# A change to a kernel

A Trainium2 kernel in raw Bass. Each change is traced through the code before it is run; then its result is given, and at the end why.

## The inputs

From the reference program:

~~~python
D_MODEL = 1024
BATCH = 1
SEQ = 512
DEPTH = 1
PLE_DIM = 256
D_MIX = D_MODEL
CONV_WIDTH = D_MIX // 2
CONV_HEADS = 8
POOL_WIDTH = D_MIX - CONV_WIDTH
POOL_WINDOWS = (2, 4, 8, 16)
POOL_GROUP = POOL_WIDTH // len(POOL_WINDOWS)
IN_PROJ_WIDTH = 3 * CONV_WIDTH + POOL_WIDTH
CONV_K = 3
PEER_HEADS = 8
PEER_QDIM = 256
PEER_HALF = PEER_QDIM // 2
N_KEYS = 128
N_EXPERTS = N_KEYS * N_KEYS
PEER_TOPK = 16
TOKEN_BLOCK = 128
EPS = 1e-6
DEPTH_2 = 2
CTX_LEN = 256
GRID_W = 64
N_MIXERS = 3
ROPE_BASE = 10000.0
BLOCK = 128
A_HEADS = 16
A_KV_HEADS = 4
A_GROUP = A_HEADS // A_KV_HEADS
A_HEAD_DIM = D_MODEL // A_HEADS
A_WIDTH = A_HEADS * A_HEAD_DIM
A_KV_WIDTH = A_KV_HEADS * A_HEAD_DIM
A_IN = 2 * A_WIDTH + 2 * A_KV_WIDTH
WINDOW = 128
B_HEADS = 16
B_NOPE = 64
B_ROPE = 32
B_V = 64
B_Q_LORA = D_MODEL // 2
B_KV_LORA = D_MODEL // 4
B_WIDTH = B_HEADS * B_V
B_IN = B_Q_LORA + B_KV_LORA + B_ROPE + B_WIDTH
C_INNER = 2 * D_MODEL
C_HEAD_DIM = 64
C_HEADS = C_INNER // C_HEAD_DIM
def setup_inputs(seed=0):
    out = dict(first_inputs(seed))
    for name, value in second_inputs(seed + 1).items():
        if name != "x":
            out[name + "_2"] = value
    return out
def setup_inputs(seed=0):
    import zlib
    import numpy as np
    out = dict(_drawn_inputs(seed))
    spreads = {}
    factors = {'g_ple': 7.696,
     'ctx_2': 3.675,
     'ada_b_2': 7.697,
     'norm_g_2': 8.0,
     'a_sink_2': 8.0,
     'b_q_norm_2': 8.0,
     'b_w_uq_2': 3.58,
     'b_kv_norm_2': 8.0}
    for name, (base, spread) in spreads.items():
        noise = np.random.default_rng([zlib.crc32(name.encode()), seed]).standard_normal(out[name].shape)
        drawn = base * np.exp(spread * noise) if base else spread * noise
        out[name] = __import__('jax').numpy.asarray(drawn.astype(out[name].dtype))
    for name, factor in factors.items():
        out[name] = (out[name] * factor).astype(out[name].dtype)
    return out
~~~

## The kernel

This version passes the check below. Parts that the changes do not touch are left out, as marked.

~~~python
import math
from collections import Counter
import numpy as np
import concourse.bass as bass
from concourse import mybir
from concourse.alu_op_type import AluOpType as ALU
F32 = mybir.dt.float32
F32R = mybir.dt.float32r
U32 = mybir.dt.uint32
AF = mybir.ActivationFunctionType
AX = mybir.AxisListType
P = 128
T = 512
# ... lines 14 to 16 left out
D = 1024
KC = D // P
EPS = 1e-6
POOL_WINDOWS = (2, 4, 8, 16)
PAD = max(POOL_WINDOWS) // 2
HEADS, TOPK, KEYS = 8, 16, 128
ENTRIES = HEADS * TOPK
RING = 4
# ... lines 25 to 28 left out
PICKED = 64
# ... lines 30 to 34 left out
QUAD = 4
# ... lines 36 to 40 left out
SBUF_AT = 16512
UNITS = dict(w_in=16, w_o=8, w_q=16, up=KEYS, down=KEYS, ple=8, a_k=2, a_v=2, a_gate=8, a_q=8, a_out=8,
             b_q=4, b_kv=2, b_kr=1, b_gate=8, b_out=8)
VECTORS = dict(g_mix=8, g_ffn=8, g_ple=8, g_final=8, conv_w=12, pool_scale=4,
               ada_b=48, norm_g=16, final_g=8, sink=16, q_norm=4, kv_norm=2)
CONSTANTS = dict(ident=P, rot_a=P, rot_b=P, iota=P, twice=PICKED, mask=3 * P, cos_a=T, sin_a=T, cos_b=T, sin_b=T)
def columns(parts):
    at, out = 0, {}
    for name, n in parts.items():
        out[name] = (at, n)
        at += n
    return out, at
VEC, N_VEC = columns(VECTORS)
CON, N_CON = columns(CONSTANTS)
# ... lines 55 to 60 stand in the diff
SPLIT_NORMS = ("mix", "ffn", "ple", "a_x", "a_ctx", "b_x", "b_ctx")
class Signals:
    def __init__(self, nc, known):
        self.nc, self.known = nc, known
# ... lines 65 to 69 left out
    def tick(self, name, key, by=1):
        assert (name, key) not in self.value, (name, key)
        self.count[name] += by
        self.value[name, key] = self.count[name]
        return self.sem(name), by
    def at(self, name, key):
        value = self.known[name, key] if self.known else 1
        return self.sem(name), value
def write(nc, d, known):
    s = Signals(nc, known)
    tick, at = s.tick, s.at
    nc.alloc_sbuf_tensor("fence", [P, 92 * T], F32)
    arena = nc.alloc_sbuf_tensor_at("arena", [P, 92 * T], F32, offset=SBUF_AT)
    def area(first, *shape):
        flat = arena[:, first * T:first * T + math.prod(shape)]
        if len(shape) == 2:
            return flat.rearrange("p (a b) -> p a b", b=shape[1])
# ... lines 87 to 92 stand in the diff
    slots = [area(2 * i, KC, P) for i in range(RING)]
    h = area(16, KC, T)
    xn = area(24, KC, T)
    xh, xl = rounded("x_high", 48, KC, T), rounded("x_low", 56, KC, T)
    ch, cl = rounded("ctx_high", 24, KC, C), rounded("ctx_low", 28, KC, C)
    hh, hl = rounded("hidden_high", 38, DOWN_RING, N), rounded("hidden_low", 41, DOWN_RING, N)
    wh = [rounded(f"weights{i}_high", 64 + 4 * i, KC, P) for i in range(2)]
    wl = [rounded(f"weights{i}_low", 66 + 4 * i, KC, P) for i in range(2)]
    vec = nc.alloc_sbuf_tensor("vec", [P, N_VEC], F32)
    con = nc.alloc_sbuf_tensor("con", [P, N_CON], F32)
    ones = nc.alloc_sbuf_tensor("ones", [P, P], F32)
    eps = nc.alloc_sbuf_tensor("eps", [P, 1], F32)
# ... lines 105 to 107 left out
    small = nc.alloc_sbuf_tensor("small", [P, 16, 8], F32)
    far_sink = nc.alloc_sbuf_tensor("far_sink", [P, 16], F32)
    psum = nc.alloc_psum_tensor("psum", [P, 8 * T], F32)
    bank = [psum[:, b * T:(b + 1) * T] for b in range(8)]
    def V(name, col=0):
        first = VEC[name][0] + col
        return vec[:, first:first + 1]
# ... lines 115 to 125 stand in the diff
    idx = [area(82, NT, ENTRIES), area(83, NT, ENTRIES)]
    gate = area(84, NT, ENTRIES)
    qf = [area(24, T), area(25, T)]
# ... lines 129 to 132 left out
    misc = arena[:, 78 * T:80 * T]
# ... lines 134 to 151 left out
    cond = area(12, 2, D)
    spent = area(89, D)
    x_rows = area(89, D)
    rows = [area(first, D) for first in (14, 72, 74, 80)]
    choice = arena[:, 85 * T:86 * T]
# ... lines 157 to 161 left out
    ple_w, emb = area(76, 2, KC, P), area(86, 2, T)
    sig = [area(46, T), area(47, T)]
    ctx, hc = area(32, KC, C), area(36, KC, C)
# ... lines 165 to 172 stand in the diff
    prob = [columns_at(first * T, 641) for first in (36, 38, 46, 90)]
    local_t = [[area(48, 4 * 3 * P), area(54, 4 * 3 * P)], [area(25, 4 * 3 * P), area(60, 4 * 3 * P)]]
    far_t = [[area(51, 2, TC), area(57, 2, TC)], [area(28, 2, TC), area(68, 2, TC)]]
# ... lines 176 to 189 left out
    b_prob = [columns_at(44 * T, TC), columns_at(44 * T + TC, TC), columns_at(60 * T, TC)]
# ... lines 191 to 193 left out
    norm_src = {"mix": h, "ffn": h, "ple": h, "final": h, "a_x": h, "b_x": h, "out": h, "a_ctx": ctx, "b_ctx": ctx,
                "b_cq": cq, "b_ckv_x": ckv[:, :, 0:T], "b_ckv_ctx": ckv[:, :, T:TC]}
    norm_dst = norm_src | {"mix": xn, "ffn": xn, "ple": xn, "a_x": xn, "b_x": xn, "out": xn, "a_ctx": hc, "b_ctx": hc}
    def gain_of(name, c):
        of = {"mix": "g_mix", "ffn": "g_ffn", "ple": "g_ple", "final": "g_final", "out": "final_g", "b_cq": "q_norm",
              "b_ckv_x": "kv_norm", "b_ckv_ctx": "kv_norm"}
        if name in of:
            return V(of[name], c)
        layer, j = "ab".index(name[0]), int(name.endswith("ctx"))
        return ada[:, layer, 1, c, j:j + 1]
    def shift_of(name, c):
        if name in ("mix", "ffn", "ple"):
# ... lines 206 to 208 left out
    def norm_parts(name):
        return (ch, cl) if name.endswith("ctx") else (xh, xl)
# ... lines 211 to 220 left out
    def quads_before(n):
        return min(QUADS, n * QUADS // (KEYS - UNDER_ROUTER - LAST_UPS))
    ADA_AT = {}
# ... lines 224 to 229 stand in the diff
    FIRST_V = PICKS - len(ROWS_AT) + 4
    for e in range(FIRST_V - 4):
        ROWS_AT["down", e] = len(ROWS_AT)
# ... lines 233 to 235 left out
    def a_tiles(t):
        if t >= NT:
            return T, [4, 5]
# ... lines 239 to 246 stand in the diff
            for c in range(chunks):
# ... lines 248 to 261 stand in the diff
            for k in range(KC):
                PE.matmul(bank[b][:, 0:N], wh[u % 2][:, k, :], xh[:, k, PICKED:T], start=k == 0, stop=False)
# ... lines 264 to 296 stand in the diff
            if n < 4:
                PE.wait_ge(*at("mixed_in", 4 + n))
# ... lines 299 to 304 stand in the diff
                                    K("ident"))
            last.then_inc(*tick("x_turned", half))
        def up_unit(i):
            if i >= 4:
                PE.wait_ge(*at("gelued", i - 4))
            elif i == 0:
                PE.wait_ge(*at("rooted", "ffn"))
            elif i >= 2:
                PE.wait_ge(*at("x_rows", i - 2))
            on_rest(unit("up", i), 4 + i % 4)
        for head in range(HEADS):
            up_unit(head * UNDER_HEAD)
            for i in range(2):
# ... lines 318 to 321 left out
                elif head:
                    PE.wait_ge(*at("found", (head - 1, i)))
                for t in range(NT):
                    last = PE.matmul(bank[i][:, t * KEYS:(t + 1) * KEYS], qf[i][:, t * P:(t + 1) * P],
                                     sub_keys[:, head * 2 + i, :], start=True, stop=True)
# ... lines 327 to 375 left out
        for n in range(KC):
# ... lines 377 to 379 left out
            elif n == 0:
                PE.wait_ge(*at("rooted", "ple"))
# ... lines 382 to 388 left out
        PE.wait_ge(*at("rooted", "final"))
# ... lines 390 to 392 left out
        def rope(key, dst, b, rows, rot):
            PE.matmul(bank[b][0:rows, 0:T], rot, dst[0:rows, 0:T], start=True, stop=True).then_inc(
                *tick("rotated", key))
        for p in range(2):
            if p == 0:
                PE.wait_ge(*at("rooted", "a_ctx"))
# ... lines 399 to 445 left out
        def a_scores(j):
# ... lines 447 to 459 left out
            if t < NT:
                first = tiles[0]
# ... lines 462 to 538 left out
        for n in range(4):
            if n == 0:
                PE.wait_ge(*at("rooted", "b_ctx"))
# ... lines 542 to 552 left out
        for n in range(KC):
            if n == 0:
                PE.wait_ge(*at("rooted", "b_ckv_ctx"))
# ... lines 556 to 569 left out
        def project(pair, step):
            w = pair % 2
            if step == 0:
                PE.wait_ge(*at(f"pair{w}_loaded", pair))
# ... lines 574 to 600 left out
        def b_scores(j):
            pair, half, t = b_job(j)
            qs = qh[pair % 2][head_rows[half], half, t * P:(t + 1) * P]
            ks = kh[pair % 2][head_rows[half], half, :]
# ... lines 605 to 613 left out
            PE.matmul(SC[j % 2][:, T:TC], qs, ks[:, T:TC], start=True, stop=True).then_inc(*tick("scored", ("b", j)))
# ... lines 615 to 624 left out
        for step in range(6):
# ... lines 626 to 641 left out
        for n in range(KC):
# ... lines 643 to 645 left out
            elif n == 0:
                PE.wait_ge(*at("exped", ("b", B_JOBS - 1)))
                PE.wait_ge(*at("prob_t", ("b", B_JOBS - 1)))
            elif n == 3:
                PE.wait_ge(*at("b_gated", 7))
            on_x(unit("b_out", n), b, parts="b_go" if n == 0 else None)
# ... lines 652 to 659 stand in the diff
                return
            ACT.wait_ge(*at(f"slot{u % RING}_loaded", u))
            if u >= 2:
                ACT.wait_ge(*at("unit", u - 2))
            ACT.activation(wh[u % 2], slots[u % RING], AF.Copy).then_inc(*tick("weights_high", u))
# ... lines 665 to 676 stand in the diff
            if name in SPLIT_NORMS:
                for c in range(chunks):
                    high = norm_parts(name)[0][:, c, :]
                    ACT.wait_ge(*at("normed", (name, c)))
                    if shift_of(name, c) is None:
                        ACT.activation(high, norm_dst[name][:, c, :], AF.Copy).then_inc(*tick("high", (name, c)))
                    else:
                        ACT.activation(high, norm_dst[name][:, c, :], AF.Identity, bias=shift_of(name, c)).then_inc(
# ... lines 685 to 714 stand in the diff
            u = unit("w_q", n)
            high_weights(u + 1)
            if n % 2 == 0:
                ACT.wait_ge(*at("unit", u))
                ACT.activation(q[:, n, :], bank[n % 4], AF.Copy).then_inc(*tick("q_a", n))
        def up_unit(i):
            u = unit("up", i)
            high_weights(u + 1)
# ... lines 723 to 729 left out
        for half in range(2):
            ACT.wait_ge(*at("x_turned", half))
            ACT.activation(x_rows[0:PICKED, half * T:(half + 1) * T], bank[6 + half][0:PICKED, :], AF.Copy).then_inc(
                *tick("x_rows", half))
        for head in range(HEADS):
            for i in range(2):
                if head:
                    ACT.wait_ge(*at("keyed", (head - 1, i)))
                ACT.activation(qf[i], q[:, head * 2 + i, :], AF.Copy).then_inc(*tick("qf", (head, i)))
# ... lines 739 to 744 left out
        def stage_gates(i):
# ... lines 746 to 749 left out
            ACT.activation(stage[half % 2][:, :, where * QUAD:(where + 1) * QUAD],
                           bank[i % 4].rearrange("p (j k) -> p k j", j=QUAD), AF.Copy).then_inc(*tick("staged", i))
        up_unit(UNDER_ROUTER)
        for a in range(3):
            ACT.wait_ge(*at("turned", a))
            ACT.activation(entry[a], bank[a], AF.Copy).then_inc(*tick("entered", a))
# ... lines 756 to 759 left out
        def hidden_high(e):
# ... lines 761 to 763 left out
            ACT.activation(hh[:, e % DOWN_RING, :], hidden[:, e % HID_RING, :], AF.Copy).then_inc(
# ... lines 765 to 788 left out
        for p in range(2):
# ... lines 790 to 792 left out
            ACT.activation(kt[:, p, 0:T], bank[2 * p], AF.Copy).then_inc(*tick("kt", p))
            ACT.wait_ge(*at("unit", u))
            ACT.activation(kt[:, p, T:TC], bank[2 * p + 1][:, 0:C], AF.Copy).then_inc(*tick("kt_ctx", p))
        for p in range(2):
            high_weights(unit("a_v", p) + 1)
            for half, (t0, nt) in enumerate(((0, 4), (4, 2))):
                ACT.wait_ge(*at(("unit_x", "unit")[half], unit("a_v", p)))
                ACT.activation(vt[:, t0:t0 + nt, p * P:(p + 1) * P],
                               bank[half][:, 0:nt * P].rearrange("p (t v) -> p t v", v=P), AF.Copy).then_inc(
                                   *tick("vt", (p, half)))
        for n in range(KC):
# ... lines 804 to 806 left out
            ACT.activation(a_go[:, n, 0:T], bank[b], AF.Silu).then_inc(*tick("a_silu", (n, 0)))
            ACT.wait_ge(*at("unit", u))
            ACT.activation(a_go[:, n, T:TC], bank[b + 1][:, 0:C], AF.Silu).then_inc(*tick("a_silu", (n, 1)))
        for i in range(8):
# ... lines 811 to 813 left out
            ACT.activation(qr[i][:, 0:T], bank[b], AF.Copy).then_inc(*tick("qr", (i, 0)))
            ACT.wait_ge(*at("unit", u))
            ACT.activation(qr[i][:, T:TC], bank[b + 1][:, 0:C], AF.Copy).then_inc(*tick("qr", (i, 1)))
        ACT.activation(mask_r[:, 3 * P:4 * P], K("ident"), AF.Copy)
        ACT.activation(mask_r[:, 0:3 * P], K("mask"), AF.Copy).then_inc(*tick("mask_r", 0))
# ... lines 819 to 827 left out
        def a_turn(j):
# ... lines 829 to 836 left out
            if near:
                first = tiles[0] * 2 * P + (t + 1) * P
# ... lines 839 to 866 left out
        for n in range(4):
# ... lines 868 to 870 left out
            ACT.activation(cq[:, n, :], bank[n], AF.Copy).then_inc(*tick("cq", n))
        for n in range(2):
# ... lines 873 to 875 left out
            ACT.activation(ckv[:, n, 0:T], bank[4 + 2 * n], AF.Copy).then_inc(*tick("ckv", (n, 0)))
            ACT.wait_ge(*at("unit", u))
            ACT.activation(ckv[:, n, T:TC], bank[5 + 2 * n][:, 0:C], AF.Copy).then_inc(*tick("ckv", (n, 1)))
# ... lines 879 to 884 left out
        ACT.activation(kh[0][0:96, 0, T:TC], bank[1][0:96, 0:C], AF.Copy).then_inc(*tick("kr", 0))
        ACT.activation(kh[0][0:96, 1, T:TC], bank[1][0:96, 0:C], AF.Copy).then_inc(*tick("kr", 1))
# ... lines 887 to 892 left out
        for n in range(KC):
# ... lines 894 to 897 left out
            ACT.activation(b_go[:, n, :], bank[n], AF.Silu).then_inc(*tick("b_silu", n))
        for n in range(2 * (TC // P)):
            t, half = divmod(n, 2)
            ACT.wait_ge(*at("v_up", n))
            ACT.activation(vp[:, t, half * T:(half + 1) * T], bank[n % 8], AF.Copy).then_inc(*tick("vp", n))
        def project(pair, step):
            k, q = kh[pair % 2], qh[pair % 2]
            if step < 2:
# ... lines 906 to 910 left out
                ACT.activation(k[64:P, 1, cols], bank[7][64:P, 0:n], AF.Copy).then_inc(*tick("k_head", (pair, step)))
            elif step % 2 == 0:
                i = step // 2 - 1
                ACT.wait_ge(*at("q_up", (pair, i)))
                ACT.activation(q[head_rows[i], i, :], bank[7][head_rows[i], :], AF.Copy).then_inc(*tick("qh", (pair, i)))
        def b_exponents(j):
            exponents("b", j, b_prob, 0, TC, B_SCALE, j - PROBS)
        def b_turn(j):
# ... lines 919 to 923 left out
            ACT.activation(b_probt[head % 2][:, :, t * P:(t + 1) * P],
                           PT[:, 0:TC].rearrange("p (n c) -> p n c", c=P), AF.Copy).then_inc(*tick("prob_t", ("b", j)))
        for step in range(6):
# ... lines 927 to 936 left out
        high_weights(unit("b_out"))
        ACT.wait_ge(*at("b_gated", 7))
        for k in range(KC):
            high_part("b_go", k, b_go[:, k, :], xh[:, k, :])
        for n in range(KC):
            high_weights(unit("b_out", n) + 1)
        ACT.wait_ge(*at("b_out", 7))
# ... lines 944 to 951 stand in the diff
            DVE.wait_ge(*at("weights_high", u))
            DVE.tensor_tensor(wl[u % 2], slots[u % RING], wh[u % 2].bitcast(F32), ALU.subtract).then_inc(
                *tick("weights", u))
        def norm(name):
            chunks, width, b = NORMS[name]
            src, dst = norm_src[name], norm_dst[name]
            DVE.wait_ge(*at("rooted", name))
            DVE.reciprocal(rstd[:, 0:width], rstd[:, 0:width]).then_inc(*tick("rstd", name))
            DVE.wait_ge(*at("rstd", name))
            def low_part(c):
# ... lines 962 to 964 left out
                DVE.scalar_tensor_tensor(low, dst[:, c, :], 0.0 if shift is None else shift, high.bitcast(F32),
                                         ALU.add, ALU.subtract).then_inc(*tick("low", (name, c)))
            for c in range(chunks):
                DVE.scalar_tensor_tensor(dst[:, c, :], src[:, c, :], gain_of(name, c), rstd[:, 0:width],
                                         ALU.mult, ALU.mult).then_inc(*tick("normed", (name, c)))
# ... lines 970 to 976 left out
        def step(key, inst):
            inst.then_inc(*tick("step", key))
            DVE.wait_ge(*at("step", key))
        def modulate(u):
            for j in ADA_AT[u]:
                DVE.wait_ge(*at(f"ada{j % ADA_RING}_in", j))
                for i in range(2):
                    if j and i == 0:
                        DVE.wait_ge(*at("ada_used", (j - 1, 0)))
                    DVE.scalar_tensor_tensor(ada_w[j % ADA_RING] if i else spent, ada_w[j % ADA_RING], 1.0,
                                             cond[:, i, :], ALU.mult, ALU.mult,
# ... lines 988 to 990 left out
        norm("mix")
        DVE.wait_ge(*at("cond", 0))
        for n in range(16):
# ... lines 994 to 1017 stand in the diff
            low_weights(u + 1)
# ... lines 1019 to 1024 stand in the diff
            u = unit("w_q", n)
            low_weights(u + 1)
            modulate(u)
# ... lines 1028 to 1030 left out
        for head in range(HEADS):
# ... lines 1032 to 1090 left out
            DVE.tensor_tensor(gate[:, :, head * TOPK:(head + 1) * TOPK], ex,
                              tot.rearrange("p (t o) -> p t o", o=1).to_broadcast([P, NT, TOPK]), ALU.mult).then_inc(
# ... lines 1093 to 1098 left out
        def use_row(step):
# ... lines 1100 to 1112 left out
            if j == PICKS:
# ... lines 1114 to 1116 left out
                DVE.tensor_tensor(row_w, row_act, row_gate, ALU.mult).then_inc(*tick("row_w", 0))
                DVE.wait_ge(*at("row_w", 0))
            if j < PICKS + 2:
                DVE.tensor_scalar(acc, one, row_w[:, col:col + 1], None, ALU.mult).then_inc(*tick("row_used", j))
            else:
                DVE.wait_ge(*at("row_used", j - 2))
                DVE.scalar_tensor_tensor(acc, one, row_w[:, col:col + 1], acc, ALU.mult, ALU.add).then_inc(
                    *tick("row_used", j))
        keys = iota.rearrange("p (o k) -> p o k", o=1).to_broadcast([P, QUAD, KEYS])
        def one_hots(i):
            b = i % 4
            first = PICKED + i * QUAD
# ... lines 1129 to 1143 left out
        def weigh_hidden(e):
# ... lines 1145 to 1149 left out
            DVE.tensor_tensor(one, one, gates, ALU.mult).then_inc(*tick("weighted", e))
# ... lines 1151 to 1157 left out
        for e in range(KEYS):
# ... lines 1159 to 1164 left out
            if e == ROWS_DONE:
                DVE.wait_ge(*at("row_used", 2 * PICKS - 1))
                DVE.tensor_tensor(row_acc[0], row_acc[0], row_acc[1], ALU.add).then_inc(*tick("row_acc", "both"))
        for n in range(KC):
            DVE.wait_ge(*at("summed_down", n))
            DVE.tensor_tensor(h[:, n, :], bank[n], h[:, n, :], ALU.add).then_inc(*tick("peer_added", n))
# ... lines 1171 to 1175 left out
        for j in range(2):
            for layer in range(2):
                gain = ada[:, layer, 1, :, j]
                DVE.scalar_tensor_tensor(gain, gain, 1.0, ng[:, layer, :], ALU.add, ALU.mult).then_inc(
# ... lines 1180 to 1184 left out
        for n in range(KC):
# ... lines 1186 to 1188 left out
            DVE.tensor_tensor(sig[n % 2], sig[n % 2], bank[4 + n % 4], ALU.mult).then_inc(*tick("ple_gated", n))
            DVE.wait_ge(*at("ple_gated", n))
            DVE.tensor_tensor(h[:, n, :], h[:, n, :], sig[n % 2], ALU.add).then_inc(*tick("ple_added", n))
# ... lines 1192 to 1196 left out
        def rope(key, dst, b, rows, cos, sin, rotated=None):
            DVE.wait_ge(*at("rotated", rotated or key))
            DVE.tensor_tensor(tmp[rows, 0:T], bank[b][rows, 0:T], sin, ALU.mult).then_inc(*tick("rope_sin", key))
            step(("rope_cos", key), DVE.tensor_tensor(dst[rows, 0:T], dst[rows, 0:T], cos, ALU.mult))
            DVE.tensor_tensor(dst[rows, 0:T], dst[rows, 0:T], tmp[rows, 0:T], ALU.add).then_inc(*tick("roped", key))
# ... lines 1202 to 1215 left out
        def maxima(key, j, lo, hi, scale, sink=None, scored=None):
# ... lines 1217 to 1221 left out
            DVE.tensor_scalar(sm[:, 1:2], sm[:, 0:1], -scale, None, ALU.mult).then_inc(*tick("maxed", (key, j)))
        def normalise(key, j, probs, n):
# ... lines 1224 to 1226 left out
            DVE.tensor_scalar(pr[:, 0:n], pr[:, 0:n], sm[:, 3:4], None, ALU.mult).then_inc(*tick("normed", (key, j)))
# ... lines 1228 to 1233 left out
        def a_gates(i, part):
# ... lines 1235 to 1238 left out
            DVE.tensor_tensor(go, bank[6][:, 0:n], go, ALU.mult).then_inc(*tick("a_gated", (i, part)))
# ... lines 1240 to 1260 left out
        for n in range(KC):
# ... lines 1262 to 1264 left out
            DVE.scalar_tensor_tensor(h[:, n, :], bank[b], ada[:, 0, 2, n, 0:1], h[:, n, :], ALU.mult, ALU.add).then_inc(
                *tick("a_out", n))
            DVE.wait_ge(*at("unit", u))
            DVE.scalar_tensor_tensor(ctx[:, n, :], bank[b + 1][:, 0:C], ada[:, 0, 2, n, 1:2], ctx[:, n, :],
                                     ALU.mult, ALU.add).then_inc(*tick("a_ctx_out", n))
# ... lines 1270 to 1294 left out
        def b_gates(pair):
            gx = b_go[:, pair, 0:T]
            DVE.wait_ge(*at("weighed", ("b", 2 * pair + 1)))
            DVE.tensor_tensor(gx, bank[6], gx, ALU.mult).then_inc(*tick("b_gated", pair))
# ... lines 1299 to 1316 left out
        for k in range(KC):
            low_part("b_go", k, b_go[:, k, :], xh[:, k, :], xl[:, k, :])
        for n in range(KC):
# ... lines 1320 to 1322 left out
            DVE.scalar_tensor_tensor(h[:, n, :], bank[b], ada[:, 1, 2, n, 0:1], h[:, n, :], ALU.mult, ALU.add).then_inc(
                *tick("b_out", n))
        DVE.wait_ge(*at("b_out", 7))
        norm("out")
# ... lines 1327 to 1341 stand in the diff
                POOL.wait_ge(*at("window", (g, span)))
                src, span = dst, 2 * span
            lo = PAD - w // 2
            POOL.tensor_tensor(pooled[:, g, :], src[:, lo:lo + T], inv_count[:, g, :], ALU.mult).then_inc(
                *tick("window", (g, "mean")))
            POOL.wait_ge(*at("window", (g, "mean")))
            POOL.tensor_tensor(pooled[:, g, :], pooled[:, g, :], up[:, g, PAD:PAD + T], ALU.subtract).then_inc(
                *tick("pooled", g))
        for i in range(UNDER_ROUTER + 1):
            u = unit("up", i) + 1
            POOL.wait_ge(*at("weights_high", u))
            POOL.tensor_tensor(wl[u % 2], slots[u % RING], wh[u % 2].bitcast(F32), ALU.subtract).then_inc(
                *tick("weights_pool", u))
        POOL.wait_ge(*at("chosen", 0))
        POOL.wait_ge(*at("chosen_moved", 0))
        for j in range(2 * PICKS):
            if j >= ROW_RING:
                POOL.wait_ge(*at("row_used", j - ROW_RING))
            col = j % PICKS
            table = d["u_rows"] if j < PICKS else d["v_rows"]
            POOL.indirect_dma_start(rows[j % ROW_RING], None, table, bass.IndirectOffsetOnAxis(
                ap=chosen[:, col:col + 1].bitcast(U32), axis=0)).then_inc(*tick(f"row{j % ROW_RING}_in", j, 16))
    def sync(SP):
        def load_unit(u):
            if RING <= u < N_UNITS:
                SP.wait_ge(*low_done(u - RING))
            if unit("down") <= u < unit("ple"):
                e = u - unit("down")
                SP.dma_start(slots[u % RING].rearrange("p k n -> p (k n)"), d["v_rows"][e * P:(e + 1) * P, :]).then_inc(
                    *tick(f"slot{u % RING}_loaded", u, 16))
            elif u < N_UNITS:
                at_u = u if u < unit("down") else u - KEYS
                SP.dma_start(slots[u % RING], d["stream"][at_u, :, :, :]).then_inc(
# ... lines 1375 to 1390 stand in the diff
                SP.wait_ge(*at("ada_used", (j - ADA_RING, 1)))
# ... lines 1392 to 1397 stand in the diff
                if j + ADA_RING < 48:
                    load_ada(j + ADA_RING)
        load_unit(unit("up") + RING)
        def load_hidden(e):
            if e >= HID_RING:
                SP.wait_ge(*at("hidden_low", e - HID_RING))
            SP.wait_ge(*at(f"hidden_out{e % 2}", e))
            load(f"hidden{e % HID_RING}_in", e, hidden[:, e % HID_RING, :], d["hidden"][e, :, :])
        def load_gates(block):
            if block >= 2:
                SP.wait_ge(*at("weighted", (block - 1) * BLOCK - 1))
            load(f"g{block % 2}_in", block, weight[:, block % 2 * STAGES:(block % 2 + 1) * STAGES, :],
                 d["G"][:, :, block * BLOCK:(block + 1) * BLOCK, :].rearrange("s p e t -> p s (e t)"))
        def store_hidden(i):
            load_unit(unit("up", i) + RING + 1)
            SP.wait_ge(*at("gelued", i))
            load(f"hidden_out{i % 2}", i, d["hidden"][i, :, :], gelued[i % 2])
        for i in range(UNDER_ROUTER + 1):
            store_hidden(i)
        SP.wait_ge(*at("x_rows", 1))
        load("x_rows_moved", 0, x_rows[PICKED:P, :], x_rows[0:PICKED, :])
        SP.wait_ge(*at("chosen", 0))
        load("chosen_moved", 0, chosen[PICKED:P, 0:PICKS], chosen[0:PICKED, PICKS:ENTRIES])
        load("row_gate_moved", 0, row_gate[PICKED:P, :], gate[0:PICKED, 0, PICKS:ENTRIES])
        for n in range(1, KEYS - UNDER_ROUTER):
            store_hidden(UNDER_ROUTER + n)
            for part in range(STAGES):
                last = (part + 1) * (STAGE // QUAD) - 1
                if quads_before(n - 1) <= last < quads_before(n):
                    SP.wait_ge(*at("staged", last))
                    load(f"g_out{part % 2}", part, d["G"][part, :, :, :], stage[part % 2])
            if n == KEYS - UNDER_ROUTER - LAST_UPS + 2:
                SP.wait_ge(*at("g_out0", STAGES - 2))
                SP.wait_ge(*at("g_out1", STAGES - 1))
# ... lines 1432 to 1443 left out
        SP.wait_ge(*at("weighted", KEYS - 1))
# ... lines 1445 to 1447 left out
        for u in range(unit("a_k") + RING + 1, unit("b_gate", 7) + RING + 1):
            load_unit(u)
            if u == unit("b_gate") + RING:
                SP.wait_ge(*at("normed", ("b_ckv_ctx", 1)))
                load("wv_loaded", 0, wv, d["wv"])
        for pair in range(8):
            if pair >= 2:
                SP.wait_ge(*at("q_up", (pair - 2, 1)))
# ... lines 1456 to 1458 left out
        SP.wait_ge(*at("normed", ("out", 7)))
        load("out_written", 0, d["out"], xn)
        SP.wait_ge(*at("out_written", 0))
# ... lines 1462 to 1486 left out
def constants():
    out = np.zeros((P, N_CON), np.float32)
    def put(name, value, row=0):
        at = CON[name][0]
# ... lines 1491 to 1510 left out
def kernel(**inputs):
# ... lines 1512 to 1514 left out
    def chunked(w):
        k, n = w.shape
        return w.reshape(k // P, P, n // P, P).transpose(2, 1, 0, 3)
    def column(v):
        return v.reshape(-1, P).T
    order = np.array([((2 * p + half) * 4 + g) * 64 + i for p in range(2) for g in range(4)
                      for half in range(2) for i in range(64)])
    wa = a["a_w_in_2"][0]
    wq, wk, wv_a, wg = wa[:, 0:1024][:, order], wa[:, 1024:1280], wa[:, 1280:1536], wa[:, 1536:][:, order]
    wq_units = chunked(wq).reshape(2, 4, P, KC, P).transpose(1, 0, 2, 3, 4).reshape(8, P, KC, P)
    wb = a["b_w_in_2"][0]
    kr = np.zeros((D, P), np.float32)
    kr[:, 32:64] = kr[:, 64:96] = wb[:, 768:800]
# ... lines 1528 to 1534 stand in the diff
    per_head = a["b_w_uq_2"][0].reshape(4, P, 8, 2, 96)
    uq = np.zeros((4, P, 8, 224), np.float32)
    uq[..., 0:96] = per_head[:, :, :, 0]
    uq[..., 128:160] = per_head[:, :, :, 1, 64:96]
# ... lines 1539 to 1544 left out
    vectors = dict(
        g_mix=column(a["g_mix"]), g_ffn=column(a["g_ffn"]), g_ple=column(a["g_ple"]),
        g_final=column(a["g_final"]), conv_w=column(a["conv_w"]), pool_scale=column(a["pool_scale"]),
# ... lines 1548 to 1552 left out
    con, inv_count = constants()
    arrays = dict(
        stream=stream, vectors=np.concatenate([vectors[k] for k in VECTORS], 1), constants=con,
        x=feature_major(a["x"][0]), ctx=feature_major(a["ctx_2"][0]), p=feature_major(a["p"][0, 0]),
        pool_w=a["pool_w"][0].transpose(1, 0, 2), inv_count=inv_count,
        sub_keys=a["sub_keys"][0].reshape(16, KEYS, P).transpose(2, 0, 1),
        ple_w=a["w_ple_proj"][0].reshape(2, P, KC, P).transpose(1, 0, 2, 3),
        ada_w=a["ada_w_2"].transpose(0, 2, 1).reshape(48, P, D),
        cond=np.broadcast_to(np.stack([a["c_2"][0], a["c_ctx_2"]]), (P, 2, D)),
# ... lines 1562 to 1575 left out
~~~

## The check

Each version is built for the chip and then run in the instruction-level simulator with its race detector on. The run must end, and the outputs must be finite and agree with the reference within bounds. A version can fail by a data race, a semaphore race, a deadlock, NaN or inf, wrong values, a read of memory that it has not written, or a refusal by the build. The simulator fills memory that was never written with NaN and refuses most reads of bytes that still belong to an earlier tile.

## Change 1, to the kernel above

~~~diff
--- before.py
+++ after.py
@@ -55,6 +55,8 @@
 FIRST, N_UNITS = columns(UNITS)
 def unit(name, n=0):
     return FIRST[name][0] + n
+W_IN = [12, 13, 14, 15, 4, 8, 5, 9, 6, 10, 7, 11, 0, 1, 2, 3]
+MIX_ORDER = [4, 5, 6, 7, 0, 1, 2, 3]
 NORMS = {"mix": (KC, T, 0), "ffn": (KC, T, 4), "ple": (KC, T, 0), "final": (KC, T, 0),
          "a_x": (KC, T, 0), "a_ctx": (KC, C, 1), "b_x": (KC, T, 0), "b_ctx": (KC, C, 1),
          "b_cq": (4, T, 0), "b_ckv_x": (2, T, 1), "b_ckv_ctx": (2, C, 2), "out": (KC, T, 0)}
@@ -87,6 +89,8 @@
         if len(shape) == 3:
             return flat.rearrange("p (a b c) -> p a b c", b=shape[1], c=shape[2])
         return flat
+    def columns_at(first, n):
+        return arena[:, first:first + n]
     def rounded(name, first, *shape):
         return nc.alloc_sbuf_tensor_at(name, [P, *shape], F32R, offset=SBUF_AT + first * T * 4)[
             tuple(slice(None) for _ in range(len(shape) + 1))]
@@ -115,11 +119,9 @@
     def K(name, rows=slice(0, P)):
         first, n = CON[name]
         return con[rows, first:first + n]
-    proj = area(32, 16, T)
+    z, up = area(32, 4, T), area(36, 4, T + 2 * PAD)
+    win = [columns_at(first * T, T + 2 * PAD) for first in (41, 43)]
     pool_w, sub_keys, inv_count = area(80, 4, P), area(85, 16, KEYS), area(76, 4, T)
-    z = area(48, 4, T + 2)
-    up = area(53, 4, T + 2 * PAD)
-    win = [area(58, 2, T + 2 * PAD), area(61, 2, T + 2 * PAD)]
     pooled = area(72, 4, T)
     mix = area(24, KC, T)
     q = area(32, 16, T)
@@ -165,8 +167,6 @@
     kt = area(40, 2, TC)
     vt = area(43, TC // P, 256)
     a_go = area(76, KC, TC)
-    def columns_at(first, n):
-        return arena[:, first:first + n]
     tmp = area(90, T)
     qr = [columns_at(8 * T + c * TC, TC) for c in range(5)] + [columns_at(72 * T + c * TC, TC) for c in range(2)] + [
         columns_at(88 * T, TC)]
@@ -224,6 +224,12 @@
     for name, n in [("w_in", n) for n in range(16)] + [("w_o", n) for n in range(8)] + [
             ("w_q", n // 3 * 2 + n % 3 // 2) for n in range(24)]:
         ADA_AT.setdefault(unit(name, n), []).append(len([j for js in ADA_AT.values() for j in js]))
+    def taken(n):
+        if n < 4:
+            return ("up_a", "up_v")[n % 2], n
+        if n < 12:
+            return ("c_gate", "z")[n % 2], (n - 4) // 2
+        return "convolved", n - 12
     ROWS_AT = {}
     for step in [("up", n) for n in range(6, 57, 2)] + [("up", n) for n in range(57, 64)]:
         ROWS_AT[step] = len(ROWS_AT)
@@ -239,8 +245,6 @@
         k0, k1 = max(0, t - 1), min(NT, t + 2)
         return T - (k1 - k0) * P, list(range(k0, k1)) + [4, 5]
     def tensor(PE):
-        PE.wait_ge(*at("vec_loaded", 0))
-        PE.wait_ge(*at("con_loaded", 0))
         PE.wait_ge(*at("filled", "eps"))
         def norm_sums(name):
             chunks, width, b = NORMS[name]
@@ -248,14 +252,14 @@
                 PE.wait_ge(*at("squared", (name, c)))
                 PE.matmul(bank[b][:, 0:width], ones[:, :], square[c % 2][:, 0:width], start=c == 0,
                           stop=c == chunks - 1).then_inc(*tick("norm_sum", (name, c)))
-        def dense(u, b, rh, rl, n, m, parts, ks, done, start=True):
+        def dense(u, b, rh, rl, n, m, parts, ks, done, order=range(KC)):
             out, w = bank[b][0:m, 0:n], u % 2
-            for k in range(ks):
+            for k in order[:ks]:
                 if parts is not None:
                     PE.wait_ge(*at("low", (parts, k)))
-                PE.matmul(out, wh[w][:, k, 0:m], rh[:, k, 0:n], start=k == 0, stop=False)
+                PE.matmul(out, wh[w][:, k, 0:m], rh[:, k, 0:n], start=k == order[0], stop=False)
                 PE.matmul(out, wh[w][:, k, 0:m], rl[:, k, 0:n], start=False, stop=False)
-                last = PE.matmul(out, wl[w][:, k, 0:m], rh[:, k, 0:n], start=False, stop=k == ks - 1)
+                last = PE.matmul(out, wl[w][:, k, 0:m], rh[:, k, 0:n], start=False, stop=k == order[ks - 1])
             last.then_inc(*tick(*done))
         def on_rest(u, b):
             PE.wait_ge(*low_done(u))
@@ -264,33 +268,32 @@
                 PE.matmul(bank[b][:, 0:N], wh[u % 2][:, k, :], xl[:, k, PICKED:T], start=False, stop=False)
                 last = PE.matmul(bank[b][:, 0:N], wl[u % 2][:, k, :], xh[:, k, PICKED:T], start=False, stop=k == KC - 1)
             last.then_inc(*tick("unit", u))
-        def on_x(u, b, m=P, parts=None):
+        def on_x(u, b, m=P, parts=None, order=range(KC)):
             PE.wait_ge(*low_done(u))
-            dense(u, b, xh, xl, T, m, parts, KC, ("unit", u))
+            dense(u, b, xh, xl, T, m, parts, KC, ("unit", u), order)
         def on_both(u, b, m=P, parts=(None, None)):
             PE.wait_ge(*at("weights", u))
             dense(u, b, xh, xl, T, m, parts[0], KC, ("unit_x", u))
             dense(u, b + 1, ch, cl, C, m, parts[1], KC, ("unit", u))
         norm_sums("mix")
         for n in range(16):
+            if n == 0:
+                PE.wait_ge(*at("rooted", "mix"))
+            elif n >= 4:
+                PE.wait_ge(*at(*taken(n - 4)))
+            on_x(unit("w_in", n), n % 4, parts="mix" if n == 0 else None)
+            if n == 12:
+                PE.wait_ge(*at("pool_w_loaded", 0))
+                for g in range(4):
+                    PE.wait_ge(*at("pooled", g))
+                    PE.matmul(bank[4 + g], pool_w[:, g, :], pooled[:, g, :], start=True, stop=True).then_inc(
+                        *tick("pool_sum", g))
+        for n in range(8):
             if n < 4:
-                if n == 0:
-                    PE.wait_ge(*at("rooted", "mix"))
+                PE.wait_ge(*at(*taken(12 + n)))
             else:
-                PE.wait_ge(*at(("proj_a", "proj_v")[n % 2], n - 4))
-            on_x(unit("w_in", n), n % 4, parts="mix" if n == 0 else None)
-        PE.wait_ge(*at("mix_loaded", 0))
-        for g in range(4):
-            PE.wait_ge(*at("pooled", g))
-            PE.matmul(bank[4 + g], pool_w[:, g, :], pooled[:, g, :], start=True, stop=True).then_inc(
-                *tick("pool_sum", g))
-        for n in range(8):
-            if n == 0:
-                PE.wait_ge(*at("proj_a", 14))
-                PE.wait_ge(*at("proj_v", 15))
-            elif n >= 4:
                 PE.wait_ge(*at("mixed_in", n - 4))
-            on_x(unit("w_o", n), n % 4, parts="mixer" if n == 0 else None)
+            on_x(unit("w_o", n), n % 4, parts="mixer" if n == 0 else None, order=MIX_ORDER)
         PE.wait_ge(*at("pool_scaled", 0))
         norm_sums("ffn")
         for n in range(16):
@@ -299,6 +302,8 @@
             else:
                 PE.wait_ge(*at(("q_a", "q_v")[n % 2], n - 4))
             on_x(unit("w_q", n), n % 4, parts="ffn" if n == 0 else None)
+        PE.wait_ge(*at("con_loaded", 0))
+        PE.wait_ge(*at("sub_keys_loaded", 0))
         for half in range(2):
             for c in range(KC // 2):
                 last = PE.transpose(bank[6 + half][0:PICKED, c * P:(c + 1) * P], xn[:, half * KC // 2 + c, 0:PICKED],
@@ -652,8 +657,6 @@
         PE.wait_ge(*at("b_out", 7))
         norm_sums("out")
     def scalar(ACT):
-        ACT.wait_ge(*at("vec_loaded", 0))
-        ACT.wait_ge(*at("con_loaded", 0))
         ACT.wait_ge(*at("filled", "eps"))
         def high_weights(u):
             if u >= N_UNITS:
@@ -665,12 +668,17 @@
         def norm(name, ready=None):
             chunks, width, b = NORMS[name]
             for c in range(chunks):
+                if name == "mix":
+                    ACT.wait_ge(*at(f"x{c // 2}_loaded", 0))
                 if ready is not None:
                     ACT.wait_ge(*at(ready, c))
                 if c >= 2:
                     ACT.wait_ge(*at("norm_sum", (name, c - 2)))
                 ACT.activation(square[c % 2][:, 0:width], norm_src[name][:, c, :], AF.Square).then_inc(
                     *tick("squared", (name, c)))
+            if name == "mix":
+                high_weights(0)
+                ACT.wait_ge(*at("vec_loaded", 0))
             ACT.wait_ge(*at("norm_sum", (name, chunks - 1)))
             ACT.activation(rstd[:, 0:width], bank[b][:, 0:width], AF.Sqrt, bias=eps[:, :],
                            scale=1.0 / (chunks * P)).then_inc(*tick("rooted", name))
@@ -685,30 +693,33 @@
                             *tick("high", (name, c)))
         def high_part(name, k, src, high):
             ACT.activation(high, src, AF.Copy).then_inc(*tick("high", (name, k)))
-        high_weights(0)
-        ACT.wait_ge(*at("x_loaded", 0))
+        ACT.activation(small[:, 0, 0:1], eps[:, :], AF.Sqrt)
         norm("mix")
-        ACT.wait_ge(*at("cond_loaded", 0))
-        ACT.activation(cond, cond, AF.Silu).then_inc(*tick("cond", 0))
         for n in range(16):
             u = unit("w_in", n)
             high_weights(u + 1)
-            if n % 2 == 0:
+            if n == 0:
+                ACT.wait_ge(*at("cond_loaded", 0))
+                ACT.activation(cond, cond, AF.Silu).then_inc(*tick("cond", 0))
+            if n % 2 == 0 and n < 12:
                 ACT.wait_ge(*at("unit", u))
-                ACT.activation(proj[:, n, :], bank[n % 4], AF.Copy).then_inc(*tick("proj_a", n))
-        ACT.wait_ge(*at("z", 0))
-        for c in range(4):
-            ACT.activation(mix[:, c, :], z[:, c, 0:T], AF.Copy, scale=V("conv_w", c)).then_inc(*tick("conv0", c))
+                ACT.activation(up[:, n, PAD:PAD + T] if n < 4 else z[:, (n - 4) // 2, :], bank[n % 4], AF.Copy).then_inc(
+                    *tick(*taken(n)))
+            if n % 2 == 0 and 6 <= n <= 12:
+                c = (n - 6) // 2
+                ACT.wait_ge(*at("z", c))
+                ACT.activation(mix[:, c, :], z[:, c, :], AF.Copy, scale=V("conv_w", 4 + c)).then_inc(*tick("conv0", c))
         for g in range(4):
             ACT.wait_ge(*at("pool_sum", g))
             ACT.activation(mix[:, 4 + g, :], bank[4 + g], AF.Copy, scale=V("pool_scale", g)).then_inc(
                 *tick("pool_scaled", 3 - g))
-        ACT.wait_ge(*at("convolved", 3))
-        ACT.wait_ge(*at("pool_scaled", 0))
-        for c in range(KC):
+        ACT.wait_ge(*at("unit", unit("w_in", 15)))
+        for c in MIX_ORDER:
+            ACT.wait_ge(*(at("convolved", c) if c < 4 else at("pool_scaled", 7 - c)))
             high_part("mixer", c, mix[:, c, :], xh[:, c, :])
         for n in range(8):
             high_weights(unit("w_o", n) + 1)
+        ACT.wait_ge(*at("con_loaded", 0))
         ACT.wait_ge(*at("mixed_in", 7))
         norm("ffn")
         for n in range(16):
@@ -944,8 +955,6 @@
         norm("out")
     def vector(DVE):
         DVE.wait_ge(*at("vec_loaded", 0))
-        DVE.wait_ge(*at("con_loaded", 0))
-        DVE.wait_ge(*at("filled", "eps"))
         def low_weights(u):
             if u >= N_UNITS:
                 return
@@ -994,24 +1003,30 @@
             u = unit("w_in", n)
             low_weights(u + 1)
             modulate(u)
-            if n % 2:
+            if n in (1, 3):
                 DVE.wait_ge(*at("unit", u))
-                DVE.tensor_copy(proj[:, n, :], bank[n % 4]).then_inc(*tick("proj_v", n))
-        DVE.wait_ge(*at("proj_a", 14))
-        DVE.wait_ge(*at("proj_v", 15))
-        DVE.wait_ge(*at("filled", "up"))
-        DVE.tensor_tensor(z[:, :, 1:T + 1], proj[:, 4:8, :], proj[:, 8:12, :], ALU.mult).then_inc(*tick("z", 0))
-        DVE.tensor_copy(up[:, :, PAD:PAD + T], proj[:, 12:16, :]).then_inc(*tick("padded", 0))
-        for c in range(4):
-            y = mix[:, c, :]
-            DVE.wait_ge(*at("conv0", c))
-            DVE.wait_ge(*at("z", 0))
-            step(("conv1", c), DVE.scalar_tensor_tensor(y, z[:, c, 1:T + 1], V("conv_w", 4 + c), y, ALU.mult, ALU.add))
-            step(("conv2", c), DVE.scalar_tensor_tensor(y, z[:, c, 2:T + 2], V("conv_w", 8 + c), y, ALU.mult, ALU.add))
-            DVE.tensor_tensor(y, y, proj[:, c, :], ALU.mult).then_inc(*tick("convolved", c))
-        for c in range(KC):
-            if c == 0:
-                DVE.wait_ge(*at("convolved", 3))
+                DVE.tensor_copy(up[:, n, PAD:PAD + T], bank[n % 4]).then_inc(*tick(*taken(n)))
+            elif n % 2 and n < 12:
+                c = (n - 4) // 2
+                DVE.wait_ge(*at("c_gate", c))
+                DVE.wait_ge(*at("unit", u))
+                DVE.tensor_tensor(z[:, c, :], bank[n % 4], z[:, c, :], ALU.mult).then_inc(*tick(*taken(n)))
+            elif n >= 8 and n % 2 == 0:
+                c = (n - 8) // 2
+                y = mix[:, c, :]
+                DVE.wait_ge(*at("conv0", c))
+                step(("conv1", c), DVE.scalar_tensor_tensor(y[:, 1:T], z[:, c, 0:T - 1], V("conv_w", c), y[:, 1:T],
+                                                            ALU.mult, ALU.add))
+                DVE.scalar_tensor_tensor(y[:, 0:T - 1], z[:, c, 1:T], V("conv_w", 8 + c), y[:, 0:T - 1],
+                                         ALU.mult, ALU.add).then_inc(*tick("conv2", c))
+            if n >= 12:
+                c = n - 12
+                DVE.wait_ge(*at("conv2", c))
+                DVE.wait_ge(*at("unit", u))
+                DVE.tensor_tensor(mix[:, c, :], bank[n % 4], mix[:, c, :], ALU.mult).then_inc(*tick(*taken(n)))
+        for c in MIX_ORDER:
+            if c >= 4:
+                DVE.wait_ge(*at("pool_scaled", 7 - c))
             low_part("mixer", c, mix[:, c, :], xh[:, c, :], xl[:, c, :])
         for n in range(8):
             u = unit("w_o", n)
@@ -1019,6 +1034,7 @@
             modulate(u)
             DVE.wait_ge(*at("unit", u))
             DVE.tensor_tensor(h[:, n, :], bank[n % 4], h[:, n, :], ALU.add).then_inc(*tick("mixed_in", n))
+        DVE.wait_ge(*at("con_loaded", 0))
         DVE.wait_ge(*at("mixed_in", 7))
         norm("ffn")
         for n in range(16):
@@ -1327,15 +1343,15 @@
     def gpsimd(POOL):
         POOL.memset(ones[:, :], 1.0)
         POOL.memset(eps[:, :], EPS).then_inc(*tick("filled", "eps"))
-        POOL.wait_ge(*at("unit", unit("w_in", 15)))
-        POOL.memset(z, 0.0)
-        POOL.memset(up, 0.0).then_inc(*tick("filled", "up"))
-        POOL.wait_ge(*at("padded", 0))
-        POOL.wait_ge(*at("mix_loaded", 0))
+        POOL.memset(up[:, :, 0:PAD], 0.0)
+        POOL.memset(up[:, :, PAD + T:T + 2 * PAD], 0.0).then_inc(*tick("filled", "up"))
+        POOL.wait_ge(*at("filled", "up"))
+        POOL.wait_ge(*at("inv_count_loaded", 0))
         for g, w in enumerate(POOL_WINDOWS):
+            POOL.wait_ge(*at(*taken(g)))
             src, span, have = up[:, g, :], 1, T + 2 * PAD
             while span < w:
-                dst = win[int(math.log2(span)) % 2][:, g % 2, :]
+                dst = win[int(math.log2(span)) % 2]
                 have -= span
                 POOL.tensor_tensor(dst[:, 0:have], src[:, 0:have], src[:, span:span + have], ALU.add).then_inc(
                     *tick("window", (g, span)))
@@ -1375,16 +1391,11 @@
                     *tick(f"slot{u % RING}_loaded", u, 16))
         def load(name, key, dst, src):
             SP.dma_start(dst, src).then_inc(*tick(name, key, 16))
-        for u in range(RING):
-            load_unit(u)
+        for c in range(4):
+            load(f"x{c}_loaded", 0, h[:, 2 * c:2 * c + 2, :], d["x"][:, 2 * c:2 * c + 2, :])
+        load_unit(0)
         load("vec_loaded", 0, vec[:, :], d["vectors"])
-        load("con_loaded", 0, con[:, :], d["constants"])
-        load("x_loaded", 0, h, d["x"])
-        load("pool_w_loaded", 0, pool_w, d["pool_w"])
-        SP.wait_ge(*at("pool_w_loaded", 0))
-        load("inv_count_loaded", 0, inv_count, d["inv_count"])
-        SP.wait_ge(*at("inv_count_loaded", 0))
-        load("mix_loaded", 0, sub_keys, d["sub_keys"])
+        load_unit(1)
         load("cond_loaded", 0, cond, d["cond"])
         def load_ada(j):
             if j >= ADA_RING:
@@ -1392,6 +1403,12 @@
             load(f"ada{j % ADA_RING}_in", j, ada_w[j % ADA_RING], d["ada_w"][j, :, :])
         for j in range(ADA_RING):
             load_ada(j)
+        for u in range(2, RING):
+            load_unit(u)
+        load("inv_count_loaded", 0, inv_count, d["inv_count"])
+        load("pool_w_loaded", 0, pool_w, d["pool_w"])
+        load("con_loaded", 0, con[:, :], d["constants"])
+        load("sub_keys_loaded", 0, sub_keys, d["sub_keys"])
         for u in range(unit("up")):
             load_unit(u + RING)
             for j in ADA_AT[u]:
@@ -1528,7 +1545,7 @@
     wu = a["expert_u"][0].reshape(KEYS, KEYS, KC, P)
     wu = wu.transpose(0, 3, 2, 1)
     stream = np.concatenate([
-        chunked(a["w_in"][0]), chunked(a["w_o"][0]), chunked(a["w_q"][0]), wu, chunked(a["w_ple_gate"][0]),
+        chunked(a["w_in"][0])[W_IN], chunked(a["w_o"][0]), chunked(a["w_q"][0]), wu, chunked(a["w_ple_gate"][0]),
         chunked(wk), chunked(wv_a), chunked(wg), wq_units, chunked(a["a_w_out_2"][0][order]),
         chunked(wb[:, 0:512]), chunked(wb[:, 512:768]), chunked(kr), chunked(wb[:, 800:1824]),
         chunked(a["b_w_out_2"][0])])
~~~

### Trace

1. Hunks in order.
   - Tables `W_IN` and `MIX_ORDER` are added.
   - `columns_at` moves up.
   - `proj` goes. `z` is at 32T, `up` at 36T with 528 columns per group, and `win` is two flat 528-column strips at 41T and 43T.
   - `taken(n)` names the release of each w_in unit.
   - PE: start waits dropped, `dense` gains `order`, w_in and pooling interleave, w_o waits `taken(12 + n)`, and waits on `con_loaded` and `sub_keys_loaded` come later.
   - ACT: x in four pieces, `high_weights(0)` inside the norm, a dummy Sqrt into `small`, evacuation to `up` and `z`, conv0 inside the loop.
   - DVE: evacuation, gating, and convolution inside the loop.
   - POOL: memsets of the `up` pads only, and per-group waits.
   - SP: new load order, with two serialising waits gone.
   - Host: `stream` permuted by `W_IN`.

2. Do the new buffers collide? `up` holds 4*528 = 2112 floats from 36*512 = 18432, ending at 20544 (40.125T). `win[0]` is 41T to 42.03T and `win[1]` is 43T to 44.03T. `z` is 32T to 36T. All lie in the old `proj` span 32T to 48T, while `xh` begins at 48T. The old `z` and `up` overlapped `xh` and `xl` and needed the wait on unit w_in 15; the new places do not. `q` reuses 32T to 48T only after unit w_q, behind `convolved` and `pooled` through PE.

3. Does the permutation match the roles? Positions 0 to 3 load chunks 12 to 15, which were the pool input. Positions 4 to 11 load 4,8,5,9,6,10,7,11, so each even/odd pair is the two old factors of z channel c. Positions 12 to 15 load 0 to 3, the output gate. `taken`: 0 is up_a 0, 1 is up_v 1, 4 is c_gate 0, 5 is z 0, 11 is z 3, 12 is convolved 0. Roles match.

4. Does the convolution lose a tap or an edge? Before, the padded z gave y[t] = w0 z[t-1] + w1 z[t] + w2 z[t+1]. Now conv0 writes the full row with `V("conv_w", 4 + c)`, conv1 adds w0 to `y[:, 1:T]` from `z[:, c, 0:T - 1]`, and conv2 adds w2 to `y[:, 0:T - 1]` from `z[:, c, 1:T]`. The missing edge terms are the zeros. conv1 is waited by `step`; conv2 is waited by `DVE.wait_ge(*at("conv2", c))` before the product. Equal up to rounding order.

5. Are PSUM banks 0 to 3 freed in time? Trips: n=4 waits up_a 0 (bank 0); n=5 waits up_v 1; n=8 waits c_gate 0; n=9 waits z 0; n=15 waits z 3 (bank 3). w_o n=0 to 3 wait convolved 0 to 3, the last readers of banks 0 to 3; n=4 waits mixed_in 0. Pool sums use banks 4 to 7: bank 4's norm sum was read before `rooted` mix, which PE has waited. `norm_sums("ffn")` returns to bank 4 after pool_scaled key 0, the fourth increment. Every reuse has a wait.

6. Can the interleaving deadlock? ACT at n=6 waits z 0, made by DVE at n=5 from c_gate 0 (ACT n=4) and unit 5. ACT n=12 waits z 3, made at DVE n=11 from c_gate 3 (ACT n=10) and unit 11. DVE's `low_weights(12)` at n=11 needs ACT's n=11 `high_weights(12)`, which needs unit 10 only. DVE n=8 needs conv0 0 (ACT n=6); n=12 needs conv0 2 (ACT n=10, z 2 from DVE n=9); n=14 needs conv0 3 (ACT n=12). DVE n=12 to 15 need conv2 0 to 3; conv2 3 is issued in that same n=14 trip. No wait points forward.

7. Can PE's stop after w_in 12 close a circle? It waits `pooled` 0 to 3, needing up_v 3 (early DVE) and `inv_count_loaded`. SP issues that load after slots 2 and 3 and the first ADA ring, which have no consumer waits. ACT n=13 and 14 need units 12 and 13, and 13 follows the pool sums, which need no ACT step beyond. At the start, ACT takes x pieces, squares, and `high_weights(0)`; squares wait only on PE sums. The cond Silu now follows `high_weights(1)`, needing only slot 1; DVE waits cond after its mix norm. No cycle appears.

8. Does ACT's early write to `mix[:, 0, :]` clobber `xn`, since both are area 24? The mix-norm readers are ACT's own high parts and DVE's low parts. conv0 0 waits z 0, later on DVE than those low parts; unit 0 also needed every low. The order holds by that wait.

9. Are `xh` and `xl` overwritten under the w_in matmuls? ACT waits `unit` w_in 15 before the first `high_part`. The body of DVE's `low_part` is left out; `convolved` 3 on the same engine has already required unit 15, so `xl` is safe regardless. The highs tick in the order 4,5,6,7,0,1,2,3; DVE loops the same list, and PE's `order=MIX_ORDER` consumes it so. start falls on k=4 and stop on k=3, one clear and one close. For c=4, key 7-4=3 is the first pool_scaled increment; c=7 gives key 0, the fourth.

10. Are the `up` pads and `win` ordered? Pads 0:8 and 520:528 are disjoint from ACT and DVE writes at 8:520. POOL waits `filled` up (count 2), then `taken(g)`. ACT and PE waits for `filled` eps need count 1, incremented first by the same engine. Shared `win` strips: group g waits its mean before g+1 writes win[0]. For w=16, have ends at 513 and 512 are read from lo 0; for w=2, 7+512=519 of 527. All written.

11. Do the dropped waits expose data? Each x piece has its own semaphore, as the Trainium skill's DMA page recommends for DMAs in flight together. ACT waits all four, and DVE reads h only after `rooted`. vec: ACT waits before `rooted`, DVE at its start. con: ACT and DVE wait before the ffn norm, PE before the transposes that use ident. pool_w is waited by PE, inv_count by POOL, and sub_keys (85T to 89T, clear of `spent` at 89T) by PE before keys. The old serial SP waits separated disjoint areas. DVE's lost wait on eps is covered by `rooted`.

12. Are the new operands legal? DVE products take one PSUM input and one SBUF input; the Trainium skill's PSUM page bars two PSUM inputs. POOL touches only SBUF. The dummy Sqrt reads `eps` after its wait; later use of `small` is far behind ACT increments. Semaphore names grow by about four; the total is not formable from the printed lines.

13. The riskiest new access is ACT's conv0 into `mix`, sharing bytes with `xn`, closed by `ACT.wait_ge(*at("z", c))`. Second is PE's mid-loop pooling, fed by unblocked loads. No printed line leaves a fault, so the forecast is a pass, with remaining doubt on left-out placements such as `square`.

Verdict before the run: it passes the check (chance of passing: 84 in 100).

### Result

The version passed the check. It also gave the right result on a Trainium2 chip.

## Why change 1 passed

A near version failed with a data race:

~~~text
RaceCondition: Single-core race (core 0)
READ(arena_49) without proper synchronization with prior op WRITE(arena_49) which is Activation instruction #47, but this READ is only synchronized with Activation instructions through #45.
Prior Instruction I-15184 : ACT Activation wait:S[pool_sum]>=1 out=[dt.float32@arena_49_set+14336:[[47104, 128], [1, 512]]] in=[dt.float32@psum_set+2048:[[4096, 128], [1, 512]], 0, dt.float32@vec_set+44:[[142, 128], [1, 1]], 0] func=ActivationFunctionType.Copy  update:S[pool_scaled]++1
[cut]
~~~

From that version to this one:

~~~diff
--- before.py
+++ after.py
@@ -716,6 +716,5 @@
         ACT.wait_ge(*at("unit", unit("w_in", 15)))
         for c in MIX_ORDER:
-            if c < 4:
-                ACT.wait_ge(*at("convolved", c))
+            ACT.wait_ge(*(at("convolved", c) if c < 4 else at("pool_scaled", 7 - c)))
             high_part("mixer", c, mix[:, c, :], xh[:, c, :])
         for n in range(8):
~~~

The easiest place to break is ACT reading back what ACT itself just wrote. It writes `mix[:, 4 + g, :]`, ticking `pool_scaled` with key 3 - g, and `high_part("mixer", c, ...)` soon reads those rows, starting at c=4 because `MIX_ORDER` begins 4,5,6,7. The change removes the old `ACT.wait_ge(*at("pool_scaled", 0))`. What replaces it is `at("pool_scaled", 7 - c)` for c >= 4: c=4 waits key 3, the g=0 increment; c=7 waits key 0, the fourth.

The near version waits only `if c < 4`. Its message names write I-15184, Activation #47, at arena+14336 = (24+4)*512, which is `mix[:, 4, :]`, fed from psum+2048 (bank 4) with vec+44 (`pool_scale` 0). The unnamed reader is likely ACT's `high_part` for c=4, since DVE's loop keeps its own `pool_scaled` wait. The reader was ordered only through #45; waiting for unit w_in 15 does not cover #47.

The rule follows from the message together with the one ACT wait that differs: queue order on ACT does not make its earlier write visible. The Trainium skill's VectorE page agrees, with measured stale same-engine reads, one of them a ScalarE accumulator output.

The trace in hindsight. The forecast was right. Step 9 decided it: it matched key 7-4=3 to the first `pool_scaled` increment and c=7 to the fourth, but never said that this wait orders ACT's reads after ACT's own writes. Step 13 ranked conv0 into `mix` as riskiest instead.

Step 5 is false in "bank 4's norm sum was read before `rooted` mix": `NORMS` gives mix bank 0; only ffn uses bank 4.

Step 6 is false in "which needs unit 10 only": `high_weights(12)` also waits `slot0_loaded` for unit 12, whose load waits unit 8's low weights. That adds no cycle.

The pass settles the doubts over semaphore count and over `square`, whose placement is left out. Step 9 left `low_part`'s body open but did not rest on it.

To carry over. When a change replaces one wait before a loop with waits per chunk and reorders the loop, check that each chunk's read still stands behind a wait that covers its own write, or an explicit drain, even when the same engine made that write.
